# A change to a kernel

A Trainium2 kernel in raw Bass. Each change is traced through the code before it is run; then its result is given, and at the end why.

## The inputs

From the reference program:

~~~python
D_MODEL = 1024
BATCH = 1
SEQ = 256
DEPTH = 2
HEAD_DIM = 64
GROUP_HEADS = 4
GROUP_WIDTH = GROUP_HEADS * HEAD_DIM
N_GROUPS = 4
MIX_WIDTH = N_GROUPS * GROUP_WIDTH
ROPE_THETA = 10000.0
EPS = 1e-6
Q_BLOCK = 128
NEG = -1e30
MLA_Q_RANK = 192
MLA_KV_RANK = 128
MLA_NOPE = 64
MLA_ROPE = 32
MLA_V = 64
MLA_QK = MLA_NOPE + MLA_ROPE
SWA_KV_HEADS = 2
WINDOW = 128
MOBA_BLOCK = 256
MOBA_TOPK = 3
D_FF = 2816
CONV_WIDTH = 3
PLE_DIM = 256
SB_COLS = 3 * GROUP_WIDTH
MLA_COLS = MLA_Q_RANK + MLA_KV_RANK + MLA_ROPE
SWA_COLS = GROUP_WIDTH + 2 * SWA_KV_HEADS * HEAD_DIM
MOBA_COLS = 3 * GROUP_WIDTH
OFF_SB = 0
OFF_MLA = OFF_SB + SB_COLS
OFF_SWA = OFF_MLA + MLA_COLS
OFF_MOBA = OFF_SWA + SWA_COLS
N_IN = OFF_MOBA + MOBA_COLS
kernel_name = 'hybrid_parallel_head_groups_block'
_drawn_inputs = setup_inputs
def setup_inputs(seed: int = 0) -> dict:
    key = jax.random.key(seed)
    ks = jax.random.split(key, 32)
    f32 = jnp.float32
    def nrm(k, shape, fan_in):
        return jax.random.normal(k, shape, f32) * (fan_in ** -0.5)
    def gain(k, shape):
        return 1.0 + 0.05 * jax.random.normal(k, shape, f32)
    L = DEPTH
    return {
        'x': jax.random.normal(ks[0], (BATCH, SEQ, D_MODEL), f32),
        'p': jax.random.normal(ks[1], (DEPTH, BATCH, SEQ, PLE_DIM), f32),
        'positions': jnp.tile(jnp.arange(SEQ, dtype=jnp.int32)[None, :], (BATCH, 1)),
        'attn_norm': gain(ks[2], (L, D_MODEL)),
        'w_in': nrm(ks[3], (L, D_MODEL, N_IN), D_MODEL),
        'mla_q_norm': gain(ks[4], (L, MLA_Q_RANK)),
        'mla_w_uq': nrm(ks[5], (L, MLA_Q_RANK, GROUP_HEADS * MLA_QK), MLA_Q_RANK),
        'mla_kv_norm': gain(ks[6], (L, MLA_KV_RANK)),
        'mla_w_ukv': nrm(ks[7], (L, MLA_KV_RANK, GROUP_HEADS * (MLA_NOPE + MLA_V)), MLA_KV_RANK),
        'mla_q_gain': gain(ks[8], (L, MLA_QK)),
        'mla_k_gain': gain(ks[9], (L, MLA_QK)),
        'swa_q_gain': gain(ks[10], (L, HEAD_DIM)),
        'swa_k_gain': gain(ks[11], (L, HEAD_DIM)),
        'swa_sinks': 0.5 * jax.random.normal(ks[12], (L, GROUP_HEADS), f32),
        'moba_q_gain': gain(ks[13], (L, HEAD_DIM)),
        'moba_k_gain': gain(ks[14], (L, HEAD_DIM)),
        'group_norm': gain(ks[15], (L, MIX_WIDTH)),
        'w_o': nrm(ks[16], (L, MIX_WIDTH, D_MODEL), MIX_WIDTH * 2 * DEPTH),
        'ffn_norm': gain(ks[17], (L, D_MODEL)),
        'w_up': nrm(ks[18], (L, D_MODEL, 2 * D_FF), D_MODEL),
        'conv_w': nrm(ks[19], (L, CONV_WIDTH, 2 * D_FF), CONV_WIDTH),
        'conv_b': 0.01 * jax.random.normal(ks[20], (L, 2 * D_FF), f32),
        'w_down': nrm(ks[21], (L, D_FF, D_MODEL), D_FF * 2 * DEPTH),
        'ple_proj': nrm(ks[22], (L, PLE_DIM, D_MODEL), PLE_DIM * 2 * DEPTH),
        'ple_gate': nrm(ks[23], (L, D_MODEL, D_MODEL), D_MODEL),
    }
def setup_inputs(seed=0):
    import zlib
    import numpy as np
    out = dict(_drawn_inputs(seed))
    spreads = {}
    factors = {'mla_q_norm': 4.667,
     'mla_q_gain': 4.278,
     'mla_k_gain': 4.526,
     'swa_q_gain': 4.066,
     'swa_k_gain': 4.485,
     'swa_sinks': 64.0,
     'moba_q_gain': 4.8,
     'moba_k_gain': 4.567,
     'conv_b': 8.0}
    for name, (base, spread) in spreads.items():
        noise = np.random.default_rng([zlib.crc32(name.encode()), seed]).standard_normal(out[name].shape)
        drawn = base * np.exp(spread * noise) if base else spread * noise
        out[name] = __import__('jax').numpy.asarray(drawn.astype(out[name].dtype))
    for name, factor in factors.items():
        out[name] = (out[name] * factor).astype(out[name].dtype)
    return out
~~~

## The kernel

This version passes the check below. Parts that the changes do not touch are left out, as marked.

~~~python
from contextlib import ExitStack
import numpy as np
import concourse.bass as bass
from concourse import mybir
F32 = mybir.dt.float32
F32R = mybir.dt.float32r
BF16 = mybir.dt.bfloat16
I32 = mybir.dt.int32
ALU = mybir.AluOpType
ACT = mybir.ActivationFunctionType
AX = mybir.AxisListType
P = 128
D = 1024
SEQ = 256
DEPTH = 2
TT = SEQ // P
KT = D // P
H = 4
HD = 64
GW = H * HD
# ... lines 21 to 23 left out
QR, KVR = 192, 128
NOPE, PE_DIM = 64, 32
# ... lines 26 to 34 left out
G_FFN, G_GROUP = 0, D
# ... lines 36 to 38 left out
S_KVN = S_QN + QR
S_SINK = S_KVN + KVR
S_ALL = S_SINK + H
S_ROW = -(-S_ALL // 16) * 16
RING = 3
DEEP = 6
(M_MLA_A, M_MLA_B, M_SB_Q, M_SB_K, M_SB_V, M_MOBA_A, M_MOBA_B, M_SWA_A, M_SWA_B, M_MOBA_V
 ) = range(10)
WIN_PARTS = [(OFF_MLA, MLA_COLS, 0, KT // 2), (OFF_MLA, MLA_COLS, KT // 2, KT // 2),
# ... lines 48 to 52 left out
WO_ROWS = [(0, 2), (2, 2), (6, 1), (7, 1), (4, 2)]
GATE_ROWS = [(0, 2), (2, 2), (4, 2), (6, 1), (7, 1)]
U_WO = len(WIN_PARTS)
U_PROJ = U_WO + len(WO_ROWS)
# ... lines 57 to 67 left out
U_GATE = U_DOWN + STEPS
# ... lines 69 to 73 left out
SLOT = 2048
UP_AT = 32
COLS = ([n * w for _, w, _, n in WIN_PARTS] + [n * D for _, n in WO_ROWS]
# ... lines 77 to 83 left out
ST_L = _cols(8)
# ... lines 85 to 88 left out
RS_MLA, RS_MOBA, RS_SWA = _cols(8), _cols(8), _cols(8)
# ... lines 90 to 92 left out
DENS = [_cols(8) for _ in range(3)]
RDEN = _cols(8)
ST_G = _cols(16)
ST_ALL = _at[0]
GROUP_ORDER = [SB, MLA, MOBA, SWA]
PER_LAYER = {
    "x_squared": 8, "roots": 12, "hn_ready": 4, "xT_ready": 12, "hT_ready": 4, "roots_wide": 1, "row_root": 1,
    "xT_high": 12, "xT_low": 12, "pr_ready": 6, "squared": 7, "sums_ready": 4, "ssk_ready": 1,
    "lat_done": 2, "lat_T": 2, "cT_ready": 2, "mla_up": 2, "mla_up_ready": 4, "v_ready": 6,
# ... lines 102 to 109 stand in the diff
    "proj_done": 3, "pp_ready": 4, "down_done": 3, "x_mlp": 4, "gate_ready": 3, "sigmoid": 4, "ple_term": 4,
    "x_done": 4, "tables": 1, "sg_landed": 16, "uq_landed": 16, "uq2_landed": 16,
    "ukv_landed": 16, "conv_landed": 16, "p_landed": 16, "ng_landed": 16,
}
PAIRED = (0, 2, 1, 3)
GROUPED = (0, 1, 2, 3)
EVEN_ODD = ((slice(0, HD), slice(0, H, 2)), (slice(HD, P), slice(1, H, 2)))
LOW_HIGH = ((slice(0, HD), slice(0, 2)), (slice(HD, P), slice(2, H)))
PART_BANKS = (5, 4, 6)
PART_COLS = (slice(512, 1024), slice(0, 512), slice(1024, 1536))
PARTS = 3
# ... lines 121 to 127 left out
def build(nc, x_in, p_cols, positions, w_in, w_uq, w_ukv, attn_cols, norm_gains,
          small_gains, w_o, w_up, conv_cols, w_down, ple_proj, ple_gate, out):
    with ExitStack() as ctx:
# ... lines 131 to 134 left out
        with nc.sbuf_tensor("raw", [P, DEEP, SLOT], F32) as raw:
            pass
        wl = sb("wl", [P, DEEP, SLOT], F32R)
# ... lines 138 to 148 left out
        above = sb("above", [P, P], BF16)
# ... lines 150 to 152 left out
        with nc.sbuf_tensor("proj_h", [P, SLOT], F32R) as proj_h:
            pass
        hT = sb("hT", [P, KT, SEQ])
        hT_hl = sb("hT_hl", [P, KT * 2 * SEQ + UP_AT], F32R)
# ... lines 157 to 162 left out
        with nc.sbuf_tensor("g_late", [P, 2, STEPS - EARLY, 2, SEQ], F32R) as g_late:
            pass
        hn = sb("hn", [P, TT, D])
        lat = sb("lat", [P, 1280])
        with nc.sbuf_tensor("mT_r", [P, 2 * H * SEQ], F32R) as mT_r:
            pass
        mT = sb("mT", [P, 2, H, SEQ])
        v_moba = sb("v_moba", [P, TT, GW])
        v_swa = sb("v_swa", [P, TT, 2 * HD])
        v_sb = sb("v_sb", [P, TT, GW])
# ... lines 173 to 175 left out
        with nc.sbuf_tensor("pT_l", [P, 2, SEQ], F32R) as pT_l:
            pass
        pT = sb("pT", [P, 2, SEQ])
        pT_h = sb("pT_h", [P, 2, SEQ], F32R)
        ng = sb("ng", [P, 2 * D])
        with nc.sbuf_tensor("uq_l", [P, 2, H * QK], F32R) as uq_l:
            pass
        uq = sb("uq", [P, 2, H * QK])
        with nc.sbuf_tensor("ukv_l", [P, H * 2 * HD], F32R) as ukv_l:
# ... lines 185 to 191 left out
        with nc.sbuf_tensor("pb_r", [P, 1536], F32R) as pb_r:
            pass
        pb = sb("pb", [P, 1536])
        with nc.sbuf_tensor("pt_r", [P, 1536], F32R) as pt_r:
            pass
        pt = sb("pt", [P, 1536])
# ... lines 198 to 200 left out
        ident = sb("ident", [P, P])
# ... lines 202 to 209 left out
        ps = ctx.enter_context(nc.psum_tensor("ps", [P, 8, 512], F32))
        mk = hT[:].rearrange("p k n -> p (k n)")[:, 0:TT * H * QK].rearrange(
            "p (t h n) -> p t h n", t=TT, h=H)
        mq = lat[:, 0:768].rearrange("p (t h n) -> p t h n", t=TT, h=H)
# ... lines 214 to 219 stand in the diff
        def w_high(u):
            a = UP_AT if U_FFN <= u < U_DOWN else 0
            return wh[u % RING][:, a:a + SLOT]
        hT_all, hU_all = (hT_hl[:, a:a + KT * 2 * SEQ].rearrange("p (k a n) -> p k a n", k=KT, a=2)
# ... lines 224 to 237 left out
        raw_landed = [sem(f"raw_landed{n}") for n in range(DEEP)]
        h_made = sem("h_made")
        l_made = sem("l_made")
# ... lines 241 to 251 left out
        F = {name: sem(name) for name in PER_LAYER}
# ... lines 253 to 265 left out
        def stat(a, n=1):
            return st[:, a:a + n]
# ... lines 268 to 271 left out
        def highs(layer, u):
            return layer * (UNITS - len(WHOLE)) + u + 1 - len(WHOLE) if u >= U_FFN else (
                layer * (UNITS - len(WHOLE)) + HIGHS[u + 1])
# ... lines 275 to 279 left out
        def _(sp):
            for t in range(TT):
                sp.dma_start(x[:, t, :], x_in[0, t * P:(t + 1) * P, :]).then_inc(x_landed[t], 16)
            for layer in range(DEPTH):
                base = before(layer)
                def load(src, u):
                    slot, k = u % DEEP, src.shape[1]
                    if layer or u >= DEEP:
                        sp.wait_ge(w_used, layer * UNITS + u - DEEP + 1 + RING)
# ... lines 289 to 318 left out
        def _(pool):
# ... lines 320 to 322 left out
            for j in range(HD // 2):
                freq = float(np.float32(ROPE_THETA ** (-2.0 * j / HD)))
                last = pool.memset(inv_freq[:, j:j + 1], freq)
# ... lines 326 to 345 left out
            for layer in range(DEPTH):
                base = before(layer)
                def low(u, done=ffn_l_made):
                    slot, n = u % DEEP, COLS[u]
                    pool.wait_ge(h_made, highs(layer, u))
                    pool.tensor_tensor(wl[:, slot, 0:n], raw[:, slot, 0:n],
                                       w_high(u)[:, 0:n].bitcast(F32), ALU.subtract
                                       ).then_inc(done, 1)
# ... lines 354 to 387 left out
                def make_tables():
                    for i, c in enumerate((S_SWAQ, S_SWAK, S_MOBAQ, S_MOBAK)):
                        def gain(a, n):
                            return sg[:, a:a + n].unsqueeze(1).broadcast_to([P, TT, n])
                        for o, table, g in (
# ... lines 393 to 395 left out
                            last = pool.tensor_tensor(o, table, g, ALU.mult)
# ... lines 397 to 427 left out
        def _(act):
# ... lines 429 to 433 left out
            for layer in range(DEPTH):
                base = before(layer)
                def high(u, halves=False):
                    slot, n, c = u % DEEP, COLS[u], 0
                    act.wait_ge(raw_landed[slot],
                                (layer * (UNITS // DEEP) + u // DEEP + 1) * 16)
                    last = u - RING
                    while last in WHOLE:
                        last -= RING
                    act.wait_ge(w_used, layer * UNITS + last + 1 + RING)
# ... lines 444 to 447 left out
                    act.activation(w_high(u)[:, c:n], raw[:, slot, c:n], ACT.Copy
                                   ).then_inc(h_made, 1)
                def x_high(n, banks, quarters=range(4)):
                    for k in quarters:
                        t, half = divmod(k, 2)
                        c = slice(4 * half, 4 * half + 4), slice(t * P, (t + 1) * P)
                        if n == 0:
                            act.wait_ge(F["hT_ready"], base["hT_ready"] + k + 1)
                            src = hT[:, c[0], c[1]]
                        else:
                            act.wait_ge(F["xT_ready"], base["xT_ready"] + n + k + 1)
                            src = ps[:, banks[k], :].rearrange("p (k n) -> p k n", k=4)
                        act.activation((hU_h if n == 4 else hT_h)[:, c[0], c[1]], src, ACT.Copy
                                       ).then_inc(F["xT_high"], 1)
                def latent_high(a, unit, layer, name):
                    n = COLS[unit]
                    act.wait_ge(raw_landed[unit], (layer * (UNITS // DEEP) + 1) * 16)
                    act.activation(a[:, 0:n], raw[:, unit, 0:n], ACT.Copy).then_inc(F[name], 1)
                def copied(dst, src, ready, n, done, **kw):
                    if ready == "unit":
                        unit_done(act, layer, n)
                    else:
                        act.wait_ge(F[ready], base[ready] + n)
                    act.activation(dst, src, ACT.Copy, **kw).then_inc(F[done], 1)
# ... lines 472 to 478 left out
                def exps(g, rs, den, order=PAIRED, parts=range(PARTS)):
                    if g:
                        act.wait_ge(F["probs_T"], base["probs_T"] + PARTS * g)
                    else:
                        act.wait_ge(F["pv_ready"], base["pv_ready"] + 1)
                    for part in parts:
                        act.wait_ge(F["softmax_bias"], base["softmax_bias"] + PARTS * g + part + 1)
                        cols = range(ST_ALL)[part_heads(order, part)]
                        w = PART_COLS[part]
                        w = (w.stop - w.start) // len(cols)
                        for i, col in enumerate(cols):
                            c = PART_COLS[part].start + i * w
                            act.activation(pb[:, c:c + w],
                                           ps[:, PART_BANKS[part], i * w:(i + 1) * w], ACT.Exp,
# ... lines 493 to 503 stand in the diff
                    return lat[:, 768 + t * GW:768 + (t + 1) * GW]
                def group_mix(n):
                    g = GROUP_ORDER[n]
                    copied(mixed(True, g),
# ... lines 508 to 532 left out
                act.dma_start(pT[:], p_cols[layer]).then_inc(F["p_landed"], 16)
# ... lines 534 to 566 left out
                act.activation(rot[:, :, 0:H * QK], mq.rearrange("p t h n -> p t (h n)"),
                               ACT.Square).then_inc(F["squared"], 1)
                for t in range(TT):
                    act.activation(
                        tmp[:, t * 256:(t + 1) * 256].rearrange("p (h n) -> p h n", h=H),
                        mkv[:, t, :, 0:NOPE], ACT.Square).then_inc(F["squared"], 1)
# ... lines 573 to 576 left out
                for b in range(3):
                    c = slice(b * 512, (b + 1) * 512)
                    act.wait_ge(F["sb_z"], base["sb_z"] + b + 1)
                    act.activation(sb_e[:, c], ps[:, 4 + b, :], ACT.Abs).then_inc(F["sb_abs"], 1)
                for b in range(3):
                    c = slice(b * 512, (b + 1) * 512)
                    act.wait_ge(F["sb_abs"], base["sb_abs"] + b + 1)
                    act.activation(sb_e[:, c], sb_e[:, c], ACT.Exp, scale=-1.0
                                   ).then_inc(F["sb_exp"], 1)
                for b in range(3):
                    c = slice(b * 512, (b + 1) * 512)
                    act.wait_ge(F["sb_exp"], base["sb_exp"] + b + 1)
# ... lines 589 to 594 left out
                act.activation(rot[:], pr[:, 1], ACT.Square).then_inc(F["squared"], 1)
# ... lines 596 to 615 left out
                for t in range(TT):
                    rooted(pr[:, 1, t, 0:384], ps[:, SWA_BANKS[t], 0:384], t, "unit", M_SWA_B,
                           "pr_ready")
                    act.activation(v_swa[:, t, :], ps[:, SWA_BANKS[t], 384:512], ACT.Identity,
                                   scale=stat(ST_X + 6 + t)).then_inc(F["v_ready"], 1)
# ... lines 621 to 638 left out
                for t in range(TT):
                    for rows, heads in LOW_HIGH:
                        copied(qk_swa[rows, heads, t * P:(t + 1) * P],
                               ps[rows, 2 + t, 0:256].rearrange("p (k n) -> p k n", k=2),
                               "swa_T", 1 + t, "swaT_ready")
                    copied(qk_swa[:, H, t * P:(t + 1) * P], ps[:, 2 + t, 256:384],
                           "swa_T", 1 + t, "swaT_ready")
# ... lines 646 to 651 stand in the diff
                            (layer * (UNITS // DEEP) + U_PROJ // DEEP + 1) * 16)
                act.activation(proj_h[:], raw[:, U_PROJ % DEEP, :], ACT.Copy
                               ).then_inc(F["proj_high"], 1)
                high(13)
                group_squares(2)
                exps(2, RS_SWA, DENS[2], GROUPED)
# ... lines 658 to 663 stand in the diff
                high(U_FFN)
                def pp_out(n):
                    copied(pp[n], ps[:, PROJ_BANKS[n], :], *(
# ... lines 667 to 677 left out
                def low_half(s, half):
                    bank = 4 * (1 - s % 2) + 2 * half
                    unit_done(act, layer, unit_up(s, half))
                    act.activation(low_halves[half], ps[:, bank:bank + 2, SEQ:2 * SEQ], ACT.Copy
                                   ).then_inc(F["low_copied"], 1)
                def taps(s, half):
                    par, bank = s % 2, 4 * (1 - s % 2) + 2 * half
# ... lines 685 to 735 left out
        def _(pe):
            pe.sem_inc(w_used, RING)
            pe.wait_ge(consts_made, 12)
            for layer in range(DEPTH):
# ... lines 740 to 775 left out
                def project_T(u, bank, columns=range(2), blocks=range(KT), halves=False):
                    slot, high = (u % DEEP, w_high(u)) if halves else unit(u)
# ... lines 778 to 799 left out
                def wide(u, n, k0, act_h, act_l, first, last, name=None):
                    slot, high = unit(u)
# ... lines 802 to 813 left out
                def scores(g, q, k):
# ... lines 815 to 822 left out
                    def tile_1(heads, bank):
                        for i, h in enumerate(heads):
                            o = ps[:, bank, i * 256:(i + 1) * 256]
                            pe.matmul(o, q(h)[:, P:SEQ], k(h)[:, 0:SEQ], start=(i == 0),
# ... lines 827 to 829 left out
                        return mm
                    tile_0(PAIRED[0:2])
# ... lines 832 to 842 stand in the diff
                                pe.matmul(o[:, 0:P], ident_b[:], prev_mask[:], start=(i == 0),
                                          stop=False, skip_group_check=True)
# ... lines 845 to 850 stand in the diff
                                         start=False, stop=True, skip_group_check=True)
                    def tile_1(i):
                        h, j = order[i], i % 2
                        return pe.matmul(ps[:, 5 + i // 2, j * 256:(j + 1) * 256],
                                         q(h)[:, P:SEQ], k(h)[:, 0:SEQ], start=False, stop=True,
                                         skip_group_check=True)
                    tile_0(2)
                    tile_1(0)
                    tile_0(3).then_inc(F["upper_rows"], 1)
                    tile_1(1).then_inc(F["scores_ready"], 1)
                    tile_1(2)
                    pe.wait_ge(F["upper_rows"], base["upper_rows"] + g + 1)
# ... lines 863 to 892 stand in the diff
                    name = "xT_low" if lows else "xT_high"
                    pe.wait_ge(F[name], base[name] + 2 * t + 2)
# ... lines 895 to 994 left out
                sb_keys(1, 0).then_inc(F["sb_z"], 1)
# ... lines 996 to 998 left out
                sb_keys(3, 0).then_inc(F["sb_z"], 1)
                sb_keys(1, 1).then_inc(F["sb_z"], 1)
# ... lines 1001 to 1033 left out
                          skip_group_check=True).then_inc(F["sb_minus"], 1)
                pe.wait_ge(F["mT_ready"], base["mT_ready"] + 2)
                mla_T(1)
# ... lines 1037 to 1052 stand in the diff
                    pe.wait_ge(F["group_done"], base["group_done"] + n + 1)
                    for k in range(2):
                        for t in range(TT):
                            mm = pe.transpose(
                                ps[:, 7, k * 256 + t * P:k * 256 + (t + 1) * P],
                                hn[:, t, g * GW + k * P:g * GW + (k + 1) * P], ident[:])
                    mm.then_inc(F["groups_T"], 1)
                def project_out(n, banks=range(4)):
                    k0, m = WO_ROWS[n]
                    act_h, act_l = mixed(True, k0 // 2), mixed(False, k0 // 2)
                    last = n == len(WO_ROWS) - 1
                    slot, high = unit(U_WO + n)
                    for b in banks:
                        t, half = divmod(b, 2)
                        cols = [slice(k * D + half * 512, k * D + half * 512 + 512)
                                for k in range(m)]
                        tok = slice(t * P, (t + 1) * P)
                        if last and b == 0:
                            for k, c in enumerate(cols):
                                pe.matmul(ps[:, b, :], act_h[:, k0 % 2 + k, tok], high[:, c],
                                          start=False, stop=False, skip_group_check=True)
                                pe.matmul(ps[:, b, :], act_h[:, k0 % 2 + k, tok], wl[:, slot, c],
                                          start=False, stop=False, skip_group_check=True)
                            pe.wait_ge(F["mix_low"], base["mix_low"] + 4)
                            for k, c in enumerate(cols):
                                mm = pe.matmul(ps[:, b, :], act_l[:, k0 % 2 + k, tok], high[:, c],
                                               start=False, stop=k == m - 1,
                                               skip_group_check=True)
                        else:
                            for k, c in enumerate(cols):
                                mm = split_product(ps[:, b, :], act_h[:, k0 % 2 + k, tok],
                                                   act_l[:, k0 % 2 + k, tok], high[:, c],
                                                   wl[:, slot, c], n == 0 and k == 0,
                                                   last and k == m - 1)
                        if last and b < 3:
                            mm.then_inc(F["wo_done"], 1)
                    if b == 3:
# ... lines 1090 to 1095 stand in the diff
                        mm = pe.transpose(ps[:, t, j * P:(j + 1) * P], rot[:, t, j * P:(j + 1) * P],
                                          ident[:])
                    mm.then_inc(F["moba_T"], 1)
                pe.wait_ge(F["pr_ready"], base["pr_ready"] + 6)
                pe.wait_ge(F["v_ready"], base["v_ready"] + 4)
                project_tile(M_MOBA_V, 0, (2, 3), 0)
                group_T(0)
# ... lines 1103 to 1110 stand in the diff
                    for j in range(3):
# ... lines 1112 to 1140 stand in the diff
                def project_p(n):
                    slot, _ = unit(U_PROJ)
                    t, half = divmod(n, 2)
                    for k in range(2):
                        c = slice(k * D + half * 512, k * D + half * 512 + 512)
                        tok = slice(t * P, (t + 1) * P)
                        mm = split_product(ps[:, PROJ_BANKS[n], :], pT_h[:, k, tok],
# ... lines 1148 to 1155 left out
                pe.wait_ge(F["proj_low"], base["proj_low"] + 2)
# ... lines 1157 to 1162 left out
                def up(s, half):
                    slot, high = unit(unit_up(s, half))
                    if half == 0 and s > 1:
                        pe.wait_ge(F["conv_done"], base["conv_done"] + (s - 1) * 4)
                    for j in range(2):
# ... lines 1168 to 1170 left out
                        bank = 4 * (1 - s % 2) + 2 * half + j
# ... lines 1172 to 1204 left out
                slot, high = unit(U_GATE)
# ... lines 1206 to 1249 left out
        def _(dve):
            tt, stt, ts = dve.tensor_tensor, dve.scalar_tensor_tensor, dve.tensor_scalar
# ... lines 1252 to 1280 left out
            def rope_tables():
# ... lines 1282 to 1284 left out
                for a in range(2):
                    dve.tensor_copy(rope_c32[:, :, a * 16:(a + 1) * 16], rope_c[:, :, 0:32:2])
                    last = dve.tensor_copy(rope_s32[:, :, a * 16:(a + 1) * 16],
                                           rope_s[:, :, a * 32:(a + 1) * 32:2])
                last.then_inc(rope_done, 1)
# ... lines 1290 to 1299 left out
            for layer in range(DEPTH):
# ... lines 1301 to 1308 left out
                def x_low(n, banks, quarters=range(4)):
                    for k in quarters:
# ... lines 1311 to 1313 left out
                        src = hT[o] if n == 0 else ps[:, banks[k], :].rearrange(
# ... lines 1315 to 1318 left out
                def latent_low(o, a, unit, n, high, low):
                    dve.wait_ge(F[high], n)
                    c = slice(0, COLS[unit])
                    tt(o[:, c], raw[:, unit, c], a[:, c].bitcast(F32), ALU.subtract
                       ).then_inc(F[low], 1)
                def rotate(i, c, n):
# ... lines 1325 to 1327 left out
                    src, r, o = view(pr[:, 1]), view(rot), view(tmp2)
                    last = tt(r, src, gc[:, i].unsqueeze(2).broadcast_to([P, TT, n, HD]), ALU.mult)
                    for a in range(2):
                        last = tt(o[:, :, :, a * w:(a + 1) * w],
# ... lines 1332 to 1335 left out
                def rotated(kh, name):
                    if kh == H:
                        tt(rot[:], rot[:], tmp2, ALU.add).then_inc(F[name], 1)
                        return
                    for t in range(TT):
                        order = [ap[:, t, 0:GW].rearrange("p (a b n) -> p b a n", a=2, b=2)
# ... lines 1342 to 1347 left out
                def low(u, halves=False):
                    slot, n, c = u % DEEP, COLS[u], 0
                    if halves:
                        c = n // 2
                        dve.wait_ge(F["sbq_high"], base["sbq_high"] + 1)
                        tt(wl[:, slot, 0:c], raw[:, slot, 0:c], w_high(u)[:, 0:c].bitcast(F32),
                           ALU.subtract).then_inc(F["sbq_low"], 1)
# ... lines 1355 to 1360 stand in the diff
                    tt(mixed(False, g), ps[:, 7, :].rearrange("p (k n) -> p k n", k=2),
                       mixed(True, g).bitcast(F32), ALU.subtract).then_inc(F["mix_low"], 1)
# ... lines 1363 to 1377 left out
                def row_max(g, rs, order=PAIRED, sinks=None):
                    if g:
                        dve.wait_ge(F["probs_ready"], base["probs_ready"] + 8 * g)
                    for part in range(PARTS):
                        heads = part_heads(order, part)
                        def col(a):
                            return st[:, a + heads.start:a + heads.stop:heads.step or 1]
                        n = len(range(ST_ALL)[heads])
                        dve.wait_ge(F["scores_ready"], base["scores_ready"] + PARTS * g + part + 1)
                        chained(dve.tensor_reduce(
                            col(MX), ps[:, PART_BANKS[part], :].rearrange("p (h n) -> p h n", h=n),
                            AX.X, ALU.max))
                        if sinks is None:
                            stt(col(NB), col(MX), -1.0, col(rs), ALU.mult, ALU.mult
                                ).then_inc(F["softmax_bias"], 1)
                            continue
                        h0 = heads.start % H
                        sink = sg[:, sinks + h0:sinks + h0 + n]
                        chained(tt(col(MX), col(MX), col(rs), ALU.mult))
                        chained(tt(col(MX), col(MX), sink, ALU.max))
                        ts(col(NB), col(MX), -1.0, None, ALU.mult
# ... lines 1399 to 1418 stand in the diff
                def group_norm(n):
# ... lines 1420 to 1428 stand in the diff
                    for k in range(4):
                        turned(layer, k)
                    x_low(0, AT_START)
                    latent_low(wl[:, M_MLA_B], pt_r, M_MLA_B, 1, "mla_high", "mla_low")
# ... lines 1433 to 1441 left out
                for t in range(TT):
                    last = ts(tmp[:, 768 + t * P:768 + (t + 1) * P], neg_ones[:],
                              stat(ST_X + 6 + t), -1.0, ALU.mult, ALU.mult)
                last.then_inc(F["roots_wide"], 1)
# ... lines 1446 to 1450 left out
                for a, c, w in ((ST_L, 0, QR), (ST_L + 2, QR, KVR), (ST_PE, QR + KVR, PE_DIM)):
                    last = dve.tensor_reduce(stat(a, 2), rot[:, :, c:c + w], AX.X, ALU.add)
                sums_made(last, 1)
                def rope32(o, src, scratch, shape):
# ... lines 1455 to 1461 left out
                    for a in range(2):
                        last = tt(two[(*at, slice(a * 16, a * 16 + 16))],
# ... lines 1464 to 1474 left out
                for t in range(TT):
                    for j, (c, w, g) in enumerate(((0, QR, S_QN), (QR, KVR, S_KVN))):
                        v = pr[:, 0, t, c:c + w]
                        last = stt(v, v, stat(ST_L + 4 + 2 * j + t), sg[:, g:g + w], ALU.mult,
                                   ALU.mult)
                    last.then_inc(F["lat_done"], 1)
# ... lines 1481 to 1483 left out
                for o, w, h in ((uq_l, uq, uq_h), (ukv_l, ukv, ukv_h)):
                    tt(o[:], w[:], h[:].bitcast(F32), ALU.subtract).then_inc(F["up_low"], 1)
                for t in range(TT):
                    dve.wait_ge(F["cT_ready"], base["cT_ready"] + t + 1)
                    tok = slice(t * P, (t + 1) * P)
                    tt(cT_l[:, :, tok], ps[:, 4 + t, 0:384].rearrange("p (k n) -> p k n", k=3),
                       cT_h[:, :, tok].bitcast(F32), ALU.subtract).then_inc(F["cT_low"], 1)
                def sb_rooted(rows, heads, bank, scale):
                    c = ps[rows, bank, :].rearrange("p (k n) -> p k n", k=2)
                    stt(qk_sb[rows, heads, :], c, scale,
                        rrow[rows].unsqueeze(1).broadcast_to([rows.stop - rows.start, 2, SEQ]),
                        ALU.mult, ALU.mult).then_inc(F["sbT_ready"], 1)
# ... lines 1496 to 1543 left out
                low(8)
                dve.wait_ge(F["tables"], base["tables"] + 1)
                rotate(2, 0, H)
                low(9)
# ... lines 1548 to 1557 stand in the diff
                dve.wait_ge(F["ng_landed"], base["ng_landed"] + 16)
                group_norm(0)
                keys_scaled(ST_S, 2, 7)
                dve.wait_ge(F["moba_T"], base["moba_T"] + 2)
                rotate(0, 0, H)
# ... lines 1563 to 1589 stand in the diff
                        t, c = quarter(b)
                        if b < 3:
                            dve.wait_ge(F[name], base[name] + b + 1)
                        else:
                            unit_done(dve, layer, unit)
                        tt(x[:, t, c], x[:, t, c], ps[:, b, :], ALU.add).then_inc(F[done], 1)
# ... lines 1596 to 1601 left out
                def summed(s, half):
                    bank = 4 * (1 - s % 2) + 2 * half
                    dve.wait_ge(F["low_copied"], base["low_copied"] + 2 * s + half + 1)
                    o = ps[:, bank:bank + 2, 0:SEQ]
                    tt(o, o, low_halves[half], ALU.add).then_inc(F["halves_summed"], 1)
                    dve.wait_ge(F["halves_summed"], base["halves_summed"] + 2 * s + half + 1)
                def taps(s, half):
                    par, bank = s % 2, 4 * (1 - s % 2) + 2 * half
                    for tap, name, before in ((1, "tap1", "tap2"), (0, "conv_done", "tap1")):
                        d = 2 - tap
                        for j in range(2):
# ... lines 1613 to 1616 left out
                            stt(o, ps[:, bank + j, 0:SEQ - d], conv[:, tap, f:f + 1], o,
                                ALU.mult, ALU.add).then_inc(F[name], 1)
                def product(s):
# ... lines 1620 to 1622 left out
                    tt(g, g, cv[s % 2][:, 2:4, :], ALU.mult).then_inc(F["prod"], 1)
# ... lines 1624 to 1642 left out
                for b in range(4):
# ... lines 1644 to 1648 left out
                    tt(x[:, t, c], x[:, t, c], hn[:, t, c], ALU.add).then_inc(F["x_done"], 1)
# ... lines 1650 to 1680 left out
~~~

## The check

Each version is built for the chip and then run in the instruction-level simulator with its race detector on. The run must end, and the outputs must be finite and agree with the reference within bounds. A version can fail by a data race, a semaphore race, a deadlock, NaN or inf, wrong values, a read of memory that it has not written, or a refusal by the build. The simulator fills memory that was never written with NaN and refuses most reads of bytes that still belong to an earlier tile.

## Change 1, to the kernel above

~~~diff
--- before.py
+++ after.py
@@ -102,8 +102,8 @@
     "mla_qk": 2, "mla_T": 2, "mT_ready": 4, "rrow_ready": 1, "uq_zero": 1, "up_high": 2, "up_low": 2, "cT_low": 2, "proj_high": 2, "proj_low": 2, "mla_high": 1, "mla_low": 1, "mla_a_high": 1, "mla_a_low": 1, "sbq_high": 1, "sbq_low": 1, "moba_qk": 1,
     "moba_T": 2, "mobaT_ready": 6, "swa_qk": 1, "swa_T": 2, "swaT_ready": 6, "sbT_ready": 3,
     "scores_ready": 9, "upper_rows": 3, "softmax_bias": 9, "sink_arg": 3,
-    "sink_exp": 1, "probs_ready": 24, "probs_T": 9, "pt_ready": 9, "pv_ready": 4,
-    "out_low": 1, "group_out": 4, "group_sq": 8, "group_done": 4, "sb_z": 3, "sb_abs": 3, "sb_exp": 3,
+    "sink_exp": 1, "probs_ready": 24, "probs_T": 9, "pt_ready": 7, "pv_ready": 4, "o_copied": 4, "o_T": 4, "pt_last": 2,
+    "out_low": 1, "group_out": 3, "group_sq": 8, "group_done": 4, "sb_z": 3, "sb_abs": 3, "sb_exp": 3,
     "sb_log": 3, "sb_soft": 3, "sp_high": 3, "sp_low": 3, "sb_minus": 3, "sb_probs": 3, "groups_T": 4, "mix_ready": 4, "mix_low": 4,
     "wo_done": 3, "x_mid": 4, "low_copied": 2 * STEPS, "halves_summed": 2 * STEPS, "tap2": 4 * STEPS, "tap1": 4 * STEPS, "conv_done": 4 * STEPS,
     "silu": STEPS, "prod": STEPS, "g_high": STEPS, "g_low": STEPS,
@@ -214,6 +214,7 @@
         mkv = pr[:, 0].rearrange("p t (h n) -> p t h n", h=H)
         pp = [pr[:, t, half] for t in range(TT) for half in range(2)]
         sb_e, sb_sp = pb, pt
+        oT = lat[:, 0:512]
         cT_h, cT_l = (a[:, 0:768].rearrange("p (k n) -> p k n", k=3) for a in (pb_r, pt_r))
         sp_h = [gT_h[:, 0].rearrange("p k n -> p (k n)"), gT_h[:, 1].rearrange("p k n -> p (k n)"),
                 gT_l[:, 0].rearrange("p k n -> p (k n)")]
@@ -493,11 +494,19 @@
                                            bias=stat(NB + col), scale=stat(rs + col),
                                            accum_out=stat(den + col)
                                            ).then_inc(F["probs_ready"], 1)
+                def probs_last(g):
+                    act.wait_ge(F["pv_ready"], base["pv_ready"] + g + 1)
+                    copied(pt[:, PART_COLS[2]], ps[:, PART_BANKS[2], :], "probs_T",
+                           PARTS * (g + 1), "pt_last")
                 def group_squares(n):
                     c = GROUP_ORDER[n] * GW
-                    act.wait_ge(F["group_out"], base["group_out"] + n + 1)
+                    if n:
+                        act.wait_ge(F["group_out"], base["group_out"] + n)
+                    else:
+                        act.wait_ge(F["o_T"], base["o_T"] + 1)
                     for t in range(TT):
-                        act.activation(junk(t), hn[:, t, c:c + GW], ACT.Square,
+                        src = hn[:, t, c:c + GW] if n else ps[:, 3, t * GW:(t + 1) * GW]
+                        act.activation(junk(t), src, ACT.Square,
                                        accum_out=stat(ST_G + 4 * n + t)
                                        ).then_inc(F["group_sq"], 1)
                 def junk(t):
@@ -646,6 +655,7 @@
                 group_squares(1)
                 exps(1, RS_MOBA, DENS[1])
                 group_mix(1)
+                probs_last(1)
                 act.wait_ge(F["p_landed"], base["p_landed"] + 16)
                 act.activation(pT_h[:], pT[:], ACT.Copy).then_inc(F["proj_high"], 1)
                 act.wait_ge(raw_landed[U_PROJ % DEEP],
@@ -658,6 +668,7 @@
                 act.wait_ge(F["sink_arg"], base["sink_arg"] + PARTS)
                 act.activation(stat(SNK, 8), stat(SNK, 8), ACT.Exp).then_inc(F["sink_exp"], 1)
                 group_mix(2)
+                probs_last(2)
                 high(14)
                 group_squares(3)
                 group_mix(3)
@@ -832,11 +843,13 @@
                     tile_1(PAIRED[0:2], 5).then_inc(F["scores_ready"], 1)
                     tile_0(PAIRED[2:4]).then_inc(F["scores_ready"], 1)
                     tile_1(PAIRED[2:4], 6).then_inc(F["scores_ready"], 1)
-                def half_scores(g, q, k, prev_mask, order):
+                def masks(g, prev_mask):
                     for i in range(4):
                         pe.matmul(ps[:, 4, i * P:(i + 1) * P], ident_b[:], causal[:],
                                   start=(i == 0), stop=False, skip_group_check=True)
-                    for bank in (5, 6):
+                    for bank in (6, 5):
+                        if bank == 5:
+                            pe.wait_ge(F["o_copied"], base["o_copied"] + g + 1)
                         for i in range(2):
                             o = ps[:, bank, i * 256:(i + 1) * 256]
                             if prev_mask is not None:
@@ -845,6 +858,7 @@
                             pe.matmul(o[:, P:256], ident_b[:], causal[:],
                                       start=(i == 0 and prev_mask is None), stop=False,
                                       skip_group_check=True)
+                def half_scores(g, q, k, order):
                     def tile_0(i):
                         h = order[i]
                         return pe.matmul(ps[:, 4, h * P:(h + 1) * P], q(h)[:, 0:P], k(h)[:, 0:P],
@@ -863,30 +877,48 @@
                     tile_0(0)
                     tile_1(3)
                     tile_0(1).then_inc(F["scores_ready"], 2)
-                def probs_T(g):
-                    for part, used in enumerate((2, 6, 8)):
+                def probs_T(g, parts=range(PARTS)):
+                    for part in parts:
+                        used = (2, 6, 8)[part]
                         pe.wait_ge(F["probs_ready"], base["probs_ready"] + 8 * g + used)
                         for j in range(4):
                             c = PART_COLS[part].start + j * P
                             mm = pe.transpose(ps[:, PART_BANKS[part], j * P:(j + 1) * P],
                                               pb[:, c:c + P], ident[:])
                         mm.then_inc(F["probs_T"], 1)
+                def head_out(i, bank):
+                    return ps[(i % 2) * HD:(i % 2 + 1) * HD, bank,
+                              (i // 2) * 256:(i // 2 + 1) * 256]
                 def pv(g, v, bank, order=PAIRED):
                     for part in range(PARTS):
-                        pe.wait_ge(F["pt_ready"], base["pt_ready"] + PARTS * g + part + 1)
+                        if g and part == 2:
+                            pe.wait_ge(F["pt_last"], base["pt_last"] + g)
+                        else:
+                            pe.wait_ge(F["pt_ready"],
+                                       base["pt_ready"] + (2 * g + 1 if g else 0) + part + 1)
                         if part == 1:
-                            for h in range(H):
-                                pe.matmul(ps[:, bank, h * HD:(h + 1) * HD],
-                                          pt[:, h * P:(h + 1) * P], v(h, 0), start=True,
-                                          stop=True, skip_group_check=True)
+                            for i, h in enumerate(order):
+                                pe.matmul(head_out(i, bank)[:, 0:P], v(h, 0),
+                                          pt[:, h * P:(h + 1) * P], start=True, stop=True,
+                                          skip_group_check=True)
                             continue
-                        for i, h in enumerate(order[part:part + 2]):
-                            for k in range(TT):
-                                c = PART_COLS[part].start + i * 256 + k * P
-                                mm = pe.matmul(ps[:, bank, 256 + h * HD:256 + (h + 1) * HD],
-                                               pt[:, c:c + P], v(h, k), start=(k == 0),
+                        for k in range(TT):
+                            for i in (part, part + 1):
+                                c = PART_COLS[part].start + (i - part) * 256 + k * P
+                                mm = pe.matmul(head_out(i, bank)[:, P:SEQ], v(order[i], k),
+                                               pt[:, c:c + P], start=(k == 0),
                                                stop=(k == TT - 1), skip_group_check=True)
                     mm.then_inc(F["pv_ready"], 1)
+                def o_turned(n, bank, order=PAIRED):
+                    pe.wait_ge(F["o_copied"], base["o_copied"] + n + 1)
+                    for t in range(TT):
+                        o = ps[:, bank, t * GW:(t + 1) * GW].rearrange(
+                            "p (a b n) -> p a b n", a=2, b=2)
+                        for j in range(2):
+                            mm = pe.transpose(o[:, :, j, :] if order == PAIRED else o[:, j],
+                                              oT[:, j * 256 + t * P:j * 256 + (t + 1) * P],
+                                              ident[:])
+                    mm.then_inc(F["o_T"], 1)
                 def latent_B(t, lows):
                     tok = slice(t * P, (t + 1) * P)
                     pe.wait_ge(F["mla_low"], base["mla_low"] + 1)
@@ -1037,16 +1069,15 @@
                 project(M_SWA_B, SWA_BANKS, 0)
                 pe.wait_ge(F["pr_ready"], base["pr_ready"] + 4)
                 pe.wait_ge(F["sb_probs"], base["sb_probs"] + 3)
-                for t in range(TT):
-                    for h in range(H):
-                        o = ps[:, 3, t * 256 + h * HD:t * 256 + (h + 1) * HD]
-                        c = PAIRED.index(h) * 256 + t * P
-                        mm = pe.matmul(o, sb_e[:, c:c + P], v_sb[:, 0, h * HD:(h + 1) * HD],
-                                       start=True, stop=(t == 0), skip_group_check=True)
-                        if t == 1:
-                            mm = pe.matmul(o, sb_e[:, 1024 + h * P:1024 + (h + 1) * P],
-                                           v_sb[:, 1, h * HD:(h + 1) * HD], start=False,
-                                           stop=True, skip_group_check=True)
+                for j in range(2):
+                    for k in range(TT):
+                        for i in (2 * j, 2 * j + 1):
+                            h = PAIRED[i]
+                            c = slice(1024 + h * P, 1024 + (h + 1) * P) if k else slice(
+                                i * 256, (i + 1) * 256)
+                            mm = pe.matmul(head_out(i, 3)[:, k * P:SEQ],
+                                           v_sb[:, k, h * HD:(h + 1) * HD], sb_e[:, c],
+                                           start=(k == 0), stop=(k == 1), skip_group_check=True)
                 mm.then_inc(F["pv_ready"], 1)
                 def group_T(n):
                     g = GROUP_ORDER[n]
@@ -1090,6 +1121,7 @@
                         mm.then_inc(w_used, 1)
                 pe.wait_ge(F["mT_ready"], base["mT_ready"] + 4)
                 scores(0, lambda h: mT[0:QK, 0, h, :], lambda h: mT[0:QK, 1, h, :])
+                o_turned(0, 3)
                 pe.wait_ge(F["moba_qk"], base["moba_qk"] + 1)
                 for t in range(TT):
                     for j in range(4):
@@ -1103,8 +1135,8 @@
                 project_tile(M_MOBA_V, 1, (2, 3), 0, part=range(0, 4))
                 probs_T(0)
                 project_tile(M_MOBA_V, 1, (2, 3), 0, part=range(4, KT))
-                pe.wait_ge(F["mix_low"], base["mix_low"] + 1)
-                pv(0, lambda h, k: mkv[:, k, h, NOPE:], 7)
+                pv(0, lambda h, k: mkv[:, k, h, NOPE:], 5)
+                masks(1, None)
                 pe.wait_ge(F["v_ready"], base["v_ready"] + 6)
                 pe.wait_ge(F["swa_qk"], base["swa_qk"] + 1)
                 for t in range(TT):
@@ -1112,29 +1144,37 @@
                         mm = pe.transpose(ps[:, 2 + t, j * P:(j + 1) * P],
                                           pr[:, 1, t, j * P:(j + 1) * P], ident[:])
                     mm.then_inc(F["swa_T"], 1)
+                pe.wait_ge(F["mix_low"], base["mix_low"] + 1)
+                o_turned(1, 7)
                 pe.wait_ge(F["mobaT_ready"], base["mobaT_ready"] + 6)
                 half_scores(1, lambda h: qk_moba[(h % 2) * HD:(h % 2 + 1) * HD, h, :],
                             lambda h: qk_moba[(h % 2) * HD:(h % 2 + 1) * HD, H + h // 2, :],
-                            None, PAIRED)
+                            PAIRED)
                 project_out(0, (0, 1))
                 pe.wait_ge(F["swaT_ready"], base["swaT_ready"] + 6)
                 project_out(0, (2,))
+                probs_T(1, (0, 1))
                 group_T(1)
+                probs_T(1, (2,))
                 project_out(0, (3,))
-                probs_T(1)
+                pv(1, lambda h, k: v_moba[:, k, h * HD:(h + 1) * HD], 5)
+                masks(2, above)
                 pe.wait_ge(F["mix_low"], base["mix_low"] + 2)
-                pv(1, lambda h, k: v_moba[:, k, h * HD:(h + 1) * HD], 7)
+                o_turned(2, 7)
                 half_scores(2, lambda h: qk_swa[(h // 2) * HD:(h // 2 + 1) * HD, h, :],
                             lambda h: qk_swa[(h // 2) * HD:(h // 2 + 1) * HD, H, :],
-                            above, GROUPED)
+                            GROUPED)
                 project_out(1, (0, 1, 2))
+                probs_T(2, (0, 1))
                 group_T(2)
+                probs_T(2, (2,))
                 project_out(1, (3,))
-                probs_T(2)
+                pv(2, lambda h, k: v_swa[:, k, (h // 2) * HD:(h // 2 + 1) * HD], 5,
+                   GROUPED)
+                project_out(2, (0, 1))
                 pe.wait_ge(F["mix_low"], base["mix_low"] + 3)
-                pv(2, lambda h, k: v_swa[:, k, (h // 2) * HD:(h // 2 + 1) * HD], 7,
-                   GROUPED)
-                project_out(2)
+                o_turned(3, 7, GROUPED)
+                project_out(2, (2, 3))
                 project_out(3, (0, 1, 2))
                 group_T(3)
                 project_out(3, (3,))
@@ -1355,6 +1395,14 @@
                     dve.wait_ge(h_made, highs(layer, u))
                     tt(wl[:, slot, c:n], raw[:, slot, c:n], w_high(u)[:, c:n].bitcast(F32),
                        ALU.subtract).then_inc(l_made, 1)
+                def low_half(u, part):
+                    slot, n = u % DEEP, COLS[u] // 2
+                    c = slice(part * n, (part + 1) * n)
+                    dve.wait_ge(h_made, highs(layer, u))
+                    last = tt(wl[:, slot, c], raw[:, slot, c], w_high(u)[:, c].bitcast(F32),
+                              ALU.subtract)
+                    if part:
+                        last.then_inc(l_made, 1)
                 def group_low(n):
                     g = GROUP_ORDER[n]
                     dve.wait_ge(F["mix_ready"], base["mix_ready"] + n + 1)
@@ -1399,20 +1447,23 @@
                            ).then_inc(F["softmax_bias"], 1)
                         tt(col(SNK), sink, col(MX), ALU.subtract).then_inc(F["sink_arg"], 1)
                 def probs_out(g):
-                    group_low(g)
                     dve.wait_ge(F["pv_ready"], base["pv_ready"] + g + 1)
-                    for part in range(PARTS):
+                    for part in range(2 if g else PARTS):
                         dve.wait_ge(F["probs_T"], base["probs_T"] + PARTS * g + part + 1)
                         dve.tensor_copy(pt[:, PART_COLS[part]], ps[:, PART_BANKS[part], :]
                                         ).then_inc(F["pt_ready"], 1)
+                    group_low(g)
                 def group_cols(ap, n):
                     c = GROUP_ORDER[n] * GW
                     return ap[:, :, c:c + GW]
                 def out_heads(n):
                     return group_cols(hn, n).rearrange("p t (h n) -> p t h n", h=H)
-                def divided(n, bank, den, pv_n):
-                    dve.wait_ge(F["pv_ready"], base["pv_ready"] + pv_n)
+                def out_copied(n, bank):
+                    dve.wait_ge(F["pv_ready"], base["pv_ready"] + n + 1)
+                    dve.tensor_copy(oT, ps[:, bank, :]).then_inc(F["o_copied"], 1)
+                def divided(n, bank, den):
                     chained(dve.reciprocal(stat(RDEN, 8), stat(den, 8)))
+                    dve.wait_ge(F["o_T"], base["o_T"] + n + 1)
                     tt(out_heads(n), ps[:, bank, :].rearrange("p (t h n) -> p t h n", t=TT, h=H),
                        stat(RDEN, 8).rearrange("p (t h) -> p t h", t=TT).unsqueeze(3)
                        .broadcast_to([P, TT, H, HD]), ALU.mult).then_inc(F["group_out"], 1)
@@ -1420,9 +1471,9 @@
                     dve.wait_ge(F["roots"], base["roots"] + (7 + n if n else 6))
                     c = GROUP_ORDER[n] * GW
                     for t in range(TT):
-                        last = stt(hn[:, t, c:c + GW], hn[:, t, c:c + GW],
-                                   stat(ST_G + 4 * n + 2 + t),
-                                   ng[:, G_GROUP + c:G_GROUP + c + GW], ALU.mult, ALU.mult)
+                        o, g = hn[:, t, c:c + GW], ng[:, G_GROUP + c:G_GROUP + c + GW]
+                        src = o if n else ps[:, 3, t * GW:(t + 1) * GW]
+                        last = stt(o, src, stat(ST_G + 4 * n + 2 + t), g, ALU.mult, ALU.mult)
                     last.then_inc(F["group_done"], 1)
                 if layer == 0:
                     dve.wait_ge(gcol_landed, 16)
@@ -1548,10 +1599,7 @@
                 keys_scaled(ST_B, H, 5)
                 chained(rotate(3, GW, H))
                 rotated(H, "moba_qk")
-                dve.wait_ge(F["pv_ready"], base["pv_ready"] + 1)
-                dve.tensor_copy(group_cols(hn, 0),
-                                ps[:, 3, :].rearrange("p (t n) -> p t n", t=TT)
-                                ).then_inc(F["group_out"], 1)
+                out_copied(0, 3)
                 dve.wait_ge(F["squared"], base["squared"] + 7)
                 head_sums(ST_S, 2, tmp2, 4)
                 row_max(0, RS_MLA)
@@ -1563,27 +1611,31 @@
                 chained(rotate(1, GW, 2))
                 probs_out(0)
                 rotated(2, "swa_qk")
-                divided(1, 7, DENS[0], 2)
+                out_copied(1, 5)
+                divided(1, 7, DENS[0])
                 low(11)
                 row_max(1, RS_MOBA)
                 group_norm(1)
                 low(12)
                 probs_out(1)
+                out_copied(2, 5)
+                divided(2, 7, DENS[1])
+                row_max(2, RS_SWA, GROUPED, S_SINK)
+                group_norm(2)
                 dve.wait_ge(F["proj_high"], base["proj_high"] + 2)
                 tt(wl[:, U_PROJ % DEEP, :], raw[:, U_PROJ % DEEP, :], proj_h[:].bitcast(F32),
                    ALU.subtract).then_inc(F["proj_low"], 1)
-                divided(2, 7, DENS[1], 3)
-                tt(pT_l[:], pT[:], pT_h[:].bitcast(F32), ALU.subtract).then_inc(F["proj_low"], 1)
-                row_max(2, RS_SWA, GROUPED, S_SINK)
-                group_norm(2)
-                low(13)
                 probs_out(2)
                 dve.wait_ge(F["probs_ready"], base["probs_ready"] + 24)
                 dve.wait_ge(F["sink_exp"], base["sink_exp"] + 1)
                 chained(tt(stat(DENS[2], 8), stat(DENS[2], 8), stat(SNK, 8), ALU.add))
-                low(14)
-                divided(3, 7, DENS[2], 4)
+                low(13)
+                out_copied(3, 5)
+                low_half(14, 0)
+                divided(3, 7, DENS[2])
+                low_half(14, 1)
                 group_norm(3)
+                tt(pT_l[:], pT[:], pT_h[:].bitcast(F32), ALU.subtract).then_inc(F["proj_low"], 1)
                 group_low(3)
                 def add_to_x(name, unit, done, quarters=range(4)):
                     for b in quarters:
~~~

### Trace

1. The hunks, in order.
- `PER_LAYER`: `pt_ready` 9→7, `group_out` 4→3, new `o_copied` 4, `o_T` 4, `pt_last` 2.
- New view `oT = lat[:, 0:512]`.
- ACT: `probs_last(g)` copies bank 6 to `pt[:, 1024:1536]`. `group_squares(0)` reads bank 3 after `o_T`. Two `probs_last` calls are added.
- PE: `half_scores` is split into `masks` (banks 4, 6, 5) and the rest; `probs_T` gains `parts`; `pv` writes transposed outputs through `head_out`; new `o_turned`.
- PE: the SB product into bank 3 is transposed; the main sequence is reordered, with `pv` in bank 5, `o_turned` in banks 3 and 7, and `project_out(2)` split around a `mix_low` wait.
- DVE: `low_half`, `out_copied`; `probs_out` moves `group_low` last; `divided` waits on `o_T`; `group_norm(0)` reads bank 3; the main sequence is reordered.

2. Counts. `probs_out` increments `pt_ready` 3, 2, 2 times, which is 7. `pv` waits at base+1..3 for g=0, then `2*g+1+part+1`: 4, 5 for g=1 and 6, 7 for g=2. `pt_last` is raised by `probs_last(1)` and `probs_last(2)`, awaited as base+1 and base+2. `group_out` comes from `divided(1..3)`; `group_squares(n)` waits base+n. `o_copied` and `o_T` each rise four times. All constants agree.

3. Does the SB product keep its partial sums? For j=0, k=0 the heads i=0 (partitions 0-63) and i=1 (64-127) start with 256 columns in bank 3; k=1 then adds columns 128:256. For j=1 the start clears bits of the same bank and quadrants, but j=0 is already finished. By the Trainium skill's PSUM page, a start clears only bits, over the bank and the written quadrants, so data stay. The operand columns match the old ones: `i*256` for k=0 and `1024+h*P` for k=1. Closed.

4. Does `pv` keep its sums? Part 0 runs k=0 for i=0,1, then k=1; part 1 writes columns 0:128 and 256:384 with single-matmul groups; part 2 runs i=2,3 the same way as part 0. No group is open when another start hits its quadrants. Bank 5 is also the source of transposed part 0, but part 0 of `pv` waits for the DVE copy from it. Closed.

5. Is the turning back right? For PAIRED, j=0 holds heads 0 and 2, which is `o[:, :, 0, :]`; j=1 holds heads 1 and 3. For GROUPED, j=0 holds heads 0 and 1, which is `o[:, 0]`. The transposes are fp32, so the narrow-element pairing rule does not apply. Heads land at `h*64` in each token half, as `divided` reads them.

6. Reuse of `oT`. `out_copied(1)` waits `pv_ready` 2, and `o_turned(0,3)` precedes `pv(0)` on PE, where matmuls complete in program order. Later copies follow `divided(1)` and `divided(2)`, which wait `o_T`. The old `mq` readers on PE (`mla_T(1)`) precede the SB product. Closed.

7. Banks. `masks(1)` writes bank 4 and 6 after `pv(0)` awaited all three `pt_ready`, and bank 5 after `o_copied` 2. `masks(2)` has `pt_ready` 5, `pt_last` 1 and `o_copied` 3. `o_turned(1,7)` follows `mix_low` 1, `o_turned(2,7)` follows `mix_low` 2, `o_turned(3,7)` follows `mix_low` 3. Bank 3 is rewritten by the second V tile only after `group_T(0)` awaited `group_done` 1, behind `group_norm(0)`. Closed.

8. Can the engines lock up around group 1? PE `masks(1)` needs `o_copied` 2; DVE reaches `out_copied(1,5)` after `group_low(0)`, whose `mix_ready` 1 needs `groups_T` 1, issued before `probs_T(0)`. `group_low(1)` needs `group_T(1)`, whose `group_done` 2 is raised before `probs_out(1)`. No cycle appears in the printed lines.

9. Does each `project_out` have its activations? `project_out(0)` uses `k0//2 = 0` and follows `mix_low` 1. `project_out(1)` uses row 2, group 1, and follows `mix_low` 2. `project_out(2)` takes `WO_ROWS[2] = (6, 1)`, so `k0//2 = 3`. Which position in `GROUP_ORDER` is group 3? The last entry `(4, 2)` uses group 2, and its branch waits `mix_low` 4 before reading `act_l`; so SWA, last in `GROUP_ORDER`, is 2, and MOBA, n=2, is 3. The low part of MOBA is written by `group_low(2)`, which raises `mix_low` to base+3.

10. In the new PE order, `project_out(2, (0, 1))` stands directly after `pv(2, ..., 5, GROUPED)` and before `pe.wait_ge(F["mix_low"], base["mix_low"] + 3)`. In the old order that wait preceded the whole of `project_out(2)`. Banks 0 and 1 call `split_product` with `act_l = mixed(False, 3)`.

11. Does another wait stand in? `pv(2)` waits `pt_ready` 6 and 7, which DVE raises inside `probs_out(2)`; but there `group_low(g)` now comes after those two copies, so neither count covers it. `pt_last` 2 comes from ACT after `group_mix(2)`, which orders the high part `mixed(True, 3)` but nothing of DVE's subtraction. `unit(12)`'s body is left out; the low half of unit 12 is made by `low(12)`, before `probs_out(1)`, so a wait for that unit would not cover it. No later DVE increment is awaited before the read.

12. Hence DVE's write `tt(mixed(False, g), ps[:, 7, :]..., ...)` for n=2 and PE's read in banks 0 and 1 are unordered. DVE may well finish first in time, since `pv(2)` is still running, but no semaphore says so. In both layers the pair stands open.

13. Remaining places. `low_half(14, 0)` and `low_half(14, 1)` cover both halves, with `l_made` raised once after the second. `probs_last(2)` waits `pv_ready` 3 before overwriting `pt`'s third part, so `pv(1)` has read it. `pT_l` moves to the end but still raises `proj_low` to 2, which PE awaits before the projection.

14. Weighing: sums, layouts, counts and bank handoffs close. The moved `project_out(2, (0, 1))` reads the MOBA low part ahead of the only wait that orders it. The missing edge is there on every schedule, so a race detector should report this SBUF read against DVE's write; wrong or unwritten values would only follow if the timing slipped. The forecast is a data race.

Verdict before the run: it fails with a data race (chance of passing: 4 in 100).

### Result

The version failed with a data race.

~~~text
RaceCondition: Single-core race (core 0)
READ(hT_hl) without proper synchronization with prior op WRITE(hT_hl) which is DVE instruction #147, but this READ is only synchronized with DVE instructions through #146.
Prior Instruction I-6109 : DVE TensorTensor wait:S[mix_ready]>=3 out=[dt.float32r@hT_hl_set+3328:[[4128, 128], [512, 2], [1, 256]]] in=[dt.float32@ps_set+3584:[[4096, 128], [1, 512]], dt.float32@hT_hl_set+3072:[[4128, 128], [512, 2], [1, 256]]] op=AluOpType.subtract  update:S[mix_low]++1
Current Instruction I-2525 :  PE Matmult out=[dt.float32@ps_set:[[4096, 128], [1, 512]]] in=[dt.float32r@wh0_set:[[2080, 128], [1, 512]], dt.float32r@hT_hl_set+3328:[[4128, 128], [1, 128]]] start_tensor_calc=False stop_tensor_calc=False tile_size=(128, 128) tile_position=(0, 0) 
~~~

## Trying a fix

Steps 10 to 12 found this fault. DVE instruction #147 is `group_low(2)`, writing `hT_hl_set+3328` and raising `mix_low`; the PE Matmult into bank 0 reads it in `project_out(2, (0, 1))`, ordered only through #146. The third `mix_low` wait must precede that read.

~~~diff
--- before.py
+++ after.py
@@ -1172,6 +1172,6 @@
                 pv(2, lambda h, k: v_swa[:, k, (h // 2) * HD:(h // 2 + 1) * HD], 5,
                    GROUPED)
+                pe.wait_ge(F["mix_low"], base["mix_low"] + 3)
                 project_out(2, (0, 1))
-                pe.wait_ge(F["mix_low"], base["mix_low"] + 3)
                 o_turned(3, 7, GROUPED)
                 project_out(2, (2, 3))
~~~

All four banks of `project_out(2)` now follow `group_low(2)` in both layers, and `o_turned(3, 7, GROUPED)` stays behind the same wait. No count changes. No deadlock should arise: `group_low(2)` needs `mix_ready` 3, fed by `group_T(2)`, and `probs_T` 8; PE issues both before the wait. The remaining risk is a later race that the first message hid, in reordered bank or `lat` uses resting on left-out lines. The printed handoffs close, so a pass is likely. Chance of passing: 87 in 100.

The patched version passed the check.

The pass confirms that the third `mix_low` wait, placed before `project_out(2, (0, 1))`, orders the reported pair, and that no later fault was hidden in the simulator; the patched version was not run on a chip. The patch cures the fault. It takes back only the move of `project_out(2, (0, 1))` above that wait, and keeps the rest of the change. The wait could also stand before `pv(2, ...)`, which would order more than needed.

## Why change 1 failed

The rule: PE may read what DVE writes only behind a wait that covers that write, and a count raised earlier on DVE does not. It comes from the Trainium skill's architecture page, which has the engines synchronise only through semaphores and calls unsynchronised access to one memory a real hazard, so a chip could multiply a stale low part; not run. Before the change, the wait stood ahead of `pv(2)` and all of `project_out(2)`.

The trace in hindsight. The forecast was right, and by the real cause. Steps 10 and 11 decided it and hold, as do step 9's choice of operand and step 2's counts. Step 11 noted that the body of `unit` is left out; the message settles that nothing in it ordered the pair. Step 6 leaned on `mla_T`, also left out. The pass of the patched version agrees with the closed steps 3 to 8 in the simulator. Step 12's claim for both layers is shown by the message for one pair in the first layer, where the count awaited is `mix_ready` 3; for the second layer it rests on the same code running in each layer.

To carry over. When a change splits a consumer and moves part of it above a semaphore wait, list every operand that part reads and find, for each, a remaining wait that covers its writer. A count raised earlier on the same engine does not cover a write that the change has moved after it.
